# A change to a kernel

A Trainium2 kernel in raw Bass. Each change is traced through the code before it is run; then its result is given, and at the end why.

## The inputs

From the reference program:

~~~python
D_MODEL = 1024
BATCH = 1
SEQ = 512
DEPTH = 2
CHUNK = 64
N_MIXERS = 2
N_A = (DEPTH + 1) // 2
N_B = DEPTH // 2
D_RNN = D_MODEL
RG_BLOCKS = 4
RG_BW = D_RNN // RG_BLOCKS
CONV_W = 4
RG_C = 8.0
SB_HEADS = 16
SB_HEAD_DIM = D_MODEL // SB_HEADS
Q_BLOCK = 128
D_FF = int(math.ceil(8 * D_MODEL / 3 / 256) * 256)
RMS_EPS = 1e-6
DEPTH_2 = 1
GRID_W = 64
HEAD_DIM = 64
NA_HEADS = 8
NA_KH_MAX = 8
NA_KW = 16
NA_QBLK = 16
NA_BAND = 2 * NA_KW
NA_W = NA_HEADS * HEAD_DIM
GQA_HEADS = 8
GQA_KV_HEADS = 2
GQA_QBLK = 128
ROPE_THETA = 10000.0
GQA_Q_W = GQA_HEADS * HEAD_DIM
GQA_KV_W = GQA_KV_HEADS * HEAD_DIM
MEM_TOKENS = 256
MEM_HEADS = 4
MEM_HEAD_DIM = 128
MEM_W = MEM_HEADS * MEM_HEAD_DIM
N_BRANCH = 3
BRANCH_WIDTH = 512
GATE_W = N_BRANCH * D_MODEL
IN_W = 3 * NA_W + GQA_Q_W + 2 * GQA_KV_W + MEM_W + GATE_W
N_EXPERTS = 16
EC_CAPACITY_FACTOR = 2
D_FF_EXPERT = 1024
LN_EPS = 1e-5
DN_ALPHA = (2 * DEPTH_2) ** 0.25
DN_BETA = (8 * DEPTH_2) ** -0.25
NEG_INF = -1e30
def setup_inputs(seed=0):
    out = dict(first_inputs(seed))
    for name, value in second_inputs(seed + 1).items():
        if name != "x":
            out[name + "_2"] = value
    return out
def setup_inputs(seed=0):
    import zlib
    import numpy as np
    out = dict(_drawn_inputs(seed))
    spreads = {}
    factors = {'norm_mix_g': 2.92,
     'a_b_r': 8.0,
     'a_b_i': 8.0,
     'b_gate_2': 8.0,
     'na_rpb_2': 29.273,
     'gqa_q_gain_2': 8.0,
     'gqa_k_gain_2': 8.0,
     'ln2_b_2': 2.75}
    for name, (base, spread) in spreads.items():
        noise = np.random.default_rng([zlib.crc32(name.encode()), seed]).standard_normal(out[name].shape)
        drawn = base * np.exp(spread * noise) if base else spread * noise
        out[name] = __import__('jax').numpy.asarray(drawn.astype(out[name].dtype))
    for name, factor in factors.items():
        out[name] = (out[name] * factor).astype(out[name].dtype)
    return out
~~~

## The kernel

This version passes the check below. Parts that the changes do not touch are left out, as marked.

~~~python
import math
from collections import namedtuple
from contextlib import ExitStack
import numpy as np
import concourse.bass as bass
from concourse import mybir
F = mybir.dt.float32
R = mybir.dt.float32r
B16 = mybir.dt.bfloat16
ALU = mybir.AluOpType
ACT = mybir.ActivationFunctionType
AX = mybir.AxisListType
T = 512
D = 1024
DC = 8
FF = 2816
FH = 11
# ... lines 18 to 20 left out
NRAW = 6
# ... lines 22 to 27 stand in the diff
NRING = 16
# ... lines 29 to 40 left out
NVEC = _at
# ... lines 42 to 48 left out
NORMS = (("gmix", 0), ("gffn", 0), ("gmix", 8), ("gffn", 8), ("gfin", 0))
# ... lines 50 to 52 left out
class Signal:
    def __init__(self, sem, known, step=1):
        self.sem, self.known, self.step, self.n, self.at = sem, known, step, 0, {}
    def did(self, *event):
        self.n += self.step
        self.at[event] = self.n
        return self.sem, self.step
    def also(self, *event):
        self.at[event] = self.n
    def __call__(self, *event):
        return self.sem, self.known[event] if self.known is not None else 1
Group = namedtuple("Group", "units total n rhs fresh k0")
Part = namedtuple("Part", "u first tiles ends")
class Order:
    def __init__(self):
# ... lines 68 to 74 stand in the diff
        b = self.free.pop(0)
        self.bank[key], self.before[key] = b, self.freed.get(b)
    def release(self, key, signal, *event):
        b = self.bank[key]
        assert b not in self.free
        self.freed[b] = (signal, event)
        self.free.append(b)
    def only(self, *which):
        self.free = list(which)
    def unit(self, name, idx, tiles):
        self.units.append((name, idx, tiles))
        return len(self.units) - 1
    def group(self, key, units, rhs, fresh=False, n=T, k0=0):
        parts = [u if isinstance(u, Part) else Part(self.unit(*u), 0, u[2], True) for u in units]
        self.groups[key] = Group(parts, sum(p.tiles for p in parts), n, rhs, fresh, k0)
        self.claim(*key)
    def tiles(self, key, k0, k1):
        g, k = self.groups[key], 0
# ... lines 93 to 100 stand in the diff
        self.group(key, units, rhs, fresh, n, k0)
        self.tiles(key, 0, self.groups[key].total)
    def lin_steps(self, key, units, rhs, done, fresh=False, n=T, size=4):
        self.group(key, units, rhs, fresh, n)
        total = self.groups[key].total
        for k in range(0, total, size):
            self.tiles(key, k, min(k + size, total))
            if k + size >= total:
                done()
# ... lines 110 to 115 stand in the diff
            next(gen, None)
def finish(gen):
    for _ in gen:
        pass
def rglru_order(o):
    def x(c):
        o.lin(("x", c), [("win", (8 + c,), 8)], "h")
    def x_scaled(c):
        o.add("x_scaled", c)
        o.release(("x", c), "scaled", "x", c)
# ... lines 126 to 132 stand in the diff
        o.add("gates", n, u)
# ... lines 134 to 148 left out
    def out(c, last):
# ... lines 150 to 157 stand in the diff
    halves = [("win", (8, slice(None), slice(4 * i, 4 * i + 4)), 4) for i in range(2)]
    o.group(("x", 0), halves, "h", True)
# ... lines 160 to 272 left out
    o.release(("rs", n), "root", "rs", n)
# ... lines 274 to 301 stand in the diff
            for i in range(3):
# ... lines 303 to 356 left out
        o.freed[b] = ("soft", ("t", DC - 1, b // 3))
    o.only(0, 1, 2, 3, 4, 5, 6, 7)
# ... lines 359 to 377 stand in the diff
            halves()
            o.tiles(key, 1, 8)
        else:
            key = ("out", 1, c, "last")
            o.lin(key, [Part(u, c % 4 // 2, 1, c % 4 == 2)], "o", fresh=c == 0, k0=DC - 1)
# ... lines 383 to 390 stand in the diff
    o.claim("mask2")
# ... lines 392 to 403 left out
        o.bank[key], o.before[key] = b, obank[b]
# ... lines 405 to 410 left out
    def gate(g, d, size=4):
# ... lines 412 to 416 left out
    def branch(g, d, size=4):
# ... lines 418 to 423 left out
    def branches(g, size=4):
# ... lines 425 to 438 left out
        units = [(g, u) for g in groups for u in range(g["n"])]
# ... lines 440 to 460 left out
    def rope(name, tile, size=4):
# ... lines 462 to 489 left out
    for h in range(4):
# ... lines 491 to 496 left out
        o.release(("mk", h), "scaled", "mk", h)
    for t in range(2):
# ... lines 499 to 505 stand in the diff
# ... lines 506 to 636 left out
        o.freed[b] = obank[b]
# ... lines 638 to 646 left out
# ... lines 647 to 653 stand in the diff
def experts_order(o, us):
# ... lines 655 to 781 left out
        for half in range(2):
# ... lines 783 to 855 left out
    for half in range(2):
        for c in range(0, DC, 2):
            o.add("out", half, c)
def whole_order():
# ... lines 860 to 864 left out
# ... lines 865 to 870 stand in the diff
    S = {}
    with ExitStack() as ctx:
        def sb(name, shape, dt=F, cx=None):
            return (cx or ctx).enter_context(nc.sbuf_tensor(name, shape, dt))
        def signal(name, step=1):
            S[name] = Signal(ctx.enter_context(nc.semaphore("s_" + name)), plan[name] if plan is not None else None, step)
            return S[name]
        PS = ctx.enter_context(nc.psum_tensor("PS", [128, 8, 512], F))
        X = sb("X", [128, DC, T])
# ... lines 880 to 885 left out
        SM = sb("SM", [128, 16])
# ... lines 887 to 889 left out
        RS = sb("RS", [128, T], F, dense)
# ... lines 891 to 893 left out
        HH = sb("HH", [128, DC, T], R, dense)
        HL = sb("HL", [128, DC, T], R, dense)
        RAW = [sb(f"RAW{i}", [128, 1024], F, dense) for i in range(NLATE)]
# ... lines 897 to 900 left out
        WH = [sb(f"WH{i}", [128, 1024], R, dense) for i in range(NSPL)]
        WL = [sb(f"WL{i}", [128, 1024], R, dense) for i in range(NSPL)]
        GX = sb("GX", [128, 2, T], F, dense)
        ph = ExitStack()
# ... lines 905 to 917 left out
        WM = sb("WM", [128, T], R, pa)
        pa.close()
# ... lines 920 to 925 stand in the diff
            ML[l] = sb(f"ML{l}", [128, FH, T], R, ph)
# ... lines 927 to 932 stand in the diff
        OL = sb("OL", [128, DC, T], R, ph)
        QK = [sb(f"QK{i}", [128, 3, T], F, ph) for i in range(2)]
# ... lines 935 to 939 left out
        ph = ExitStack()
        YP = [sb(f"YP{i}", [128, 2, 4, T], R, ph) for i in range(2)]
        ACC = sb("ACC", [128, DC, T], F, ph)
# ... lines 943 to 957 left out
        PG = [sb(f"PG{i}", [128, T], F, pg) for i in range(4)]
# ... lines 959 to 961 left out
        NV, BI = [None] * 2, [None] * 2
# ... lines 963 to 973 left out
        GH = sb("GH", [128, DC, T], R, ph)
        GL = sb("GL", [128, DC, T], R, ph)
# ... lines 976 to 996 left out
        PE = sb("PE", [128, 4, 256], R, px)
        HG = [sb("HG", [128, 512], F, px)[:, :], C[:, CST["ones"] + 2048:CST["ones"] + 2560]]
        HT = [t.rearrange("p (c n) -> p c n", n=128) for t in HG]
        late = [sb(f"SL{i}", [128, 2048], F, px) for i in (15, 10, 11)]
# ... lines 1001 to 1010 left out
        SL = early + late + once + x_slots
# ... lines 1012 to 1014 left out
        SD = sb("SD", [128, 3, 4], F, px)
# ... lines 1016 to 1020 left out
        d_raw = [signal(f"d_raw{i}", 16) for i in range(NRAW)]
# ... lines 1022 to 1025 left out
        lin, red, att, tr, ex = (signal(n) for n in ("lin", "red", "att", "tr", "ex"))
        whs, hi, sq, root, gate, soft, prob, turn, silu, yout, xnat, lnx = (signal(n) for n in (
            "whs", "hi", "sq", "root", "gate", "soft", "prob", "turn", "silu", "yout", "xnat", "lnx"))
        wlo, summed, lo, rsv, scaled, conv, xup, turned, stick, smax, masked, gated, roped, route, xs, mul, ln = (
# ... lines 1030 to 1035 stand in the diff
            return C[:, CST[n] + a:CST[n] + a + w]
# ... lines 1037 to 1044 left out
        RQ = {f"q{c}": AF[:, 8 * (c % 2):8 * (c % 2) + 8] for c in range(4)}
        ROPE = {"k": (KS[:, 0, :], KS[:, 1, :])}
        for c in range(4):
            ROPE[f"q{c}"] = YP[1][:, 0, c, :], YP[1][:, 1, c, :]
# ... lines 1049 to 1056 stand in the diff
            return PS[:, o.bank[key], :]
# ... lines 1058 to 1065 left out
        def freed(*key):
            name, event = o.before[key]
            return S[name](*event)
# ... lines 1069 to 1083 left out
        where.update((i, j) for j, i in enumerate(ring))
        issue = ring[:NEARLY] + [SPARE[0][0]] + ring[NEARLY:NEARLY + 2] + [SPARE[1][0], SPARE[2][0]] + ring[NEARLY + 2:]
        turns = [where[i] for i in range(len(SL))]
        for i in range(len(SL), len(loads)):
            while i > spare.get(turns[0], i):
                turns.pop(0)
            where[i] = turns.pop(0)
            turns.append(where[i])
# ... lines 1092 to 1104 stand in the diff
                    src = src.rearrange("c p n -> p c n")
                elif by_k or name == "wout" and isinstance(idx[0], slice):
                    src = src.rearrange("c p a n -> p c a n")
# ... lines 1108 to 1114 stand in the diff
                    e.wait_ge(*lin(*o.last(("br", 0, DC - 1))))
                elif n == 7:
                    e.wait_ge(*lo("g", DC - 1))
# ... lines 1118 to 1142 left out
                else:
                    dst = SL[j][:, :].rearrange("p (e f n) -> p e f n", e=2, f=2)
# ... lines 1145 to 1152 left out
        def pool_program(e):
# ... lines 1154 to 1156 left out
                e.memset(XB[i][:, 0:4], 0.0).then_inc(*pool.did("pad", i))
# ... lines 1158 to 1163 stand in the diff
                    e.tensor_tensor(RI[p][:, 1, :], RI[p][:, 1, :], XC[2 * (n % 2) + p][:, :], ALU.mult).then_inc(
# ... lines 1165 to 1203 left out
                elif kind == "x_turn":
                    tb, = a
                    e.wait_ge(*tr("xt", tb, 1))
                    e.wait_ge(*hi("xh", tb))
                    e.tensor_tensor(XL[:, tb, :], XF[:, tb, :], XH[:, tb, :].bitcast(F), ALU.subtract).then_inc(
                        *xnl.did(tb))
                elif kind == "branch" and a[0] == 1:
# ... lines 1211 to 1220 stand in the diff
                e.wait_ge(*sa(n, c - 1))
                e.tensor_tensor(SA[:, :], SA[:, :], SQ[:, c % 2, :], ALU.add).then_inc(*sa.did(n, c))
        def x_ready(e, n, c):
            if n == 0:
                e.wait_ge(*d_x[c]())
            else:
# ... lines 1227 to 1237 stand in the diff
            e.wait_ge(*smax("m", *key))
            e.activation(P, Sc, ACT.Exp, bias=SM[:, 4 * k + 1:4 * k + 2], scale=scale,
                         accum_out=SM[:, 4 * k + 2:4 * k + 3]).then_inc(*prob.did(*key))
        def act_turn(e, key, dst, n):
            e.wait_ge(*tr(*key))
            e.activation(dst, bank(*key)[:, 0:128 * n].rearrange("p (j q) -> p j q", j=n), ACT.Copy).then_inc(
                *turn.did(*key))
        def act_program(e):
            for c in range(DC):
                e.dma_start(X[:, c, :], I["x"][:, c, :]).then_inc(*d_x[c].did())
            for kind, *a in o.steps:
# ... lines 1249 to 1252 left out
                elif kind == "high":
                    n, c = a
                    name, i = NORMS[n]
# ... lines 1256 to 1266 stand in the diff
                    for c in range(DC):
                        e.activation(S0[:, c, :], X[:, c, :], ACT.Square).then_inc(*sq.did(0, c))
                    e.activation(SM[:, 0:1], vec("eps", 0), ACT.Sqrt).then_inc(*gate.did("lam", 3))
# ... lines 1270 to 1323 left out
                elif kind == "gelu":
                    n, = a
                    for p in range(2):
                        e.wait_ge(*scaled("gt", 2 * n + p))
                        e.activation(GG[p][:, :], GG[p][:, :], ACT.Gelu_apprx_tanh).then_inc(*gate.did("gelu", n, p))
                elif kind == "scan_out":
                    n, *ps = a
                    for p in ps or range(2):
                        e.wait_ge(*conv("y", n, p))
# ... lines 1333 to 1340 stand in the diff
                elif kind == "scores":
                    c, _ = a
# ... lines 1343 to 1539 left out
                elif kind == "out" and a[1] % 4 == 0:
                    half, c = a
                    e.wait_ge(*tr("ot", half, c))
                    for y in range(2):
                        e.activation(X[:, c + y, 256 * half:256 * half + 256], bank("ot", half, c)[:, 256 * y:256 * y + 256],
                                     ACT.Identity, bias=vec("l2b", c + y), scale=vec("l2g", c + y)).then_inc(
                            *lnx.did("out", half, c + y))
                    if half and c == 4:
                        for z in (0, 4):
                            e.wait_ge(*lnx("out", 1, z + 1))
                            e.dma_start(OUT[z:z + 2, :, 256:512].rearrange("c p n -> p c n"), X[:, z:z + 2, 256:512]).then_inc(
# ... lines 1551 to 1559 stand in the diff
        def dve_scaled(e, dst, src, done, event, m=1.0, r=None):
            r = RS[:, 0:T] if r is None else r
            e.wait_ge(*lin(*done))
            if m == 1.0:
                e.tensor_tensor(dst, src, r, ALU.mult).then_inc(*scaled.did(*event))
            else:
                e.scalar_tensor_tensor(out=dst, in0=src, scalar=m, in1=r, op0=ALU.mult, op1=ALU.mult).then_inc(
                    *scaled.did(*event))
# ... lines 1568 to 1580 left out
        def dve_program(e):
            for kind, *a in o.steps:
# ... lines 1583 to 1586 left out
# ... lines 1587 to 1596 stand in the diff
# ... lines 1597 to 1665 left out
                elif kind == "add_x":
# ... lines 1667 to 1669 left out
                    e.wait_ge(*lin(*o.last(key)))
                    if m == 1.0:
                        e.tensor_tensor(X[:, c, :], X[:, c, :], bank(*key), ALU.add).then_inc(*xup.did(*key))
                    else:
                        e.scalar_tensor_tensor(out=X[:, c, :], in0=bank(*key), scalar=m, in1=X[:, c, :], op0=ALU.mult,
# ... lines 1675 to 1687 stand in the diff
# ... lines 1688 to 1955 left out
                    e.tensor_reduce(m4, lg, AX.X, ALU.add).then_inc(*route.did("sum"))
# ... lines 1957 to 1994 left out
                    e.tensor_tensor(PQ[:, :], bank("pos")[:, 0:128], CH[:, :].bitcast(F), ALU.mult).then_inc(
                        *route.did("pq"))
# ... lines 1997 to 2058 left out
                elif kind == "out" and a[1] % 4:
                    half, c = a
                    e.wait_ge(*tr("ot", half, c))
                    for y in range(2):
                        e.tensor_scalar(X[:, c + y, 256 * half:256 * half + 256], bank("ot", half, c)[:, 256 * y:256 * y + 256],
                                        vec("l2g", c + y), vec("l2b", c + y), ALU.mult, ALU.add).then_inc(
                            *ln.did("out", half, c + y))
        def pe_tiles(e, key, k0, k1):
# ... lines 2067 to 2073 stand in the diff
                            e.wait_ge(*wlo("u", u))
                        if k == 0 and o.before[key]:
                            e.wait_ge(*freed(*key))
                        xh, xl = pe_operand(e, g, key, g.k0 + k)
# ... lines 2078 to 2081 left out
                        if t == nt - 1 and ends:
                            m.then_inc(*lin.did("u", u))
                            if k == g.total - 1:
                                lin.also("g", *key)
# ... lines 2086 to 2091 stand in the diff
                    e.wait_ge(*lo("h", {"x": 0, "g": 1 + 2 * key[1], "qkv": 2, "qm": 4}[key[0]], k))
                return HH[:, k, :], HL[:, k, :]
            if g.rhs == "y":
                if g.fresh:
                    e.wait_ge(*lo("y", k))
# ... lines 2097 to 2122 left out
        def pe_program(e):
# ... lines 2124 to 2129 stand in the diff
                        m = e.matmul(bank("warm0"), WM[:, 0:128], WM[:, :], start=True, stop=True)
# ... lines 2131 to 2141 left out
                        *red.did("rs", n))
# ... lines 2143 to 2149 stand in the diff
                            if o.before["ri", n, p, w]:
# ... lines 2151 to 2219 left out
                elif kind == "natural":
# ... lines 2221 to 2225 left out
                    else:
                        _, c, j = key
                        e.wait_ge(*scaled("nv", c))
                        pe_turn(e, key, [NB[:, cb, 128 * hf:128 * hf + 128] for cb in (2 * j, 2 * j + 1) for hf in range(2)])
                elif kind == "mv":
# ... lines 2231 to 2237 stand in the diff
                            mh, ml = (M[:, k, 128 * t:128 * t + 128] for M in (MMH, MML))
# ... lines 2239 to 2345 left out
                elif kind == "residual":
                    for tb in range(4):
                        for h in range(2):
                            if o.before["mix", tb, h]:
                                e.wait_ge(*freed("mix", tb, h))
                            for c in range(4):
                                if tb == 0:
                                    e.wait_ge(*xup("final", 4 * h + c))
                                e.matmul(bank("mix", tb, h)[:, 128 * c:128 * c + 128], rows(tb, h)[:, c, :], ident,
# ... lines 2355 to 2361 stand in the diff
                    for tb in tbs:
                        xh, xl = (G[:, k, 128 * tb:128 * tb + 128] for G in (GH, GL))
# ... lines 2364 to 2614 left out
    half = 32
# ... lines 2616 to 2623 left out
        st = np.clip(col - 8, 0, 48)
# ... lines 2625 to 2635 left out
    vec = np.zeros((128, NVEC), np.float32)
# ... lines 2637 to 2676 left out
        "wg": np.stack([_tiles(w) for w in f["ffn_w_gate"]]),
        "wu": np.stack([_tiles(w) for w in f["ffn_w_up"]]),
        "wd": np.stack([np.stack([_tiles(w[:1408]), _tiles(w[1408:])]) for w in wd]),
        "wqkv": _tiles(f["b_w_qkv"][0]),
        "wbo": _tiles(f["b_w_out"][0]),
# ... lines 2682 to 2705 left out
~~~

## The check

Each version is built for the chip and then run in the instruction-level simulator with its race detector on. The run must end, and the outputs must be finite and agree with the reference within bounds. A version can fail by a data race, a semaphore race, a deadlock, NaN or inf, wrong values, a read of memory that it has not written, or a refusal by the build. The simulator fills memory that was never written with NaN and refuses most reads of bytes that still belong to an earlier tile.

## Change 1, to the kernel above

~~~diff
--- before.py
+++ after.py
@@ -22,6 +22,8 @@
 NLATE = 4
 NSPL = 3
 AHEAD = 2
+HALVES = 2 * NSPL
+W11, T1, T3, W22, W21, T2, T4 = range(7)
 NE = 16
 CAP = 64
 NEARLY = 10
@@ -68,7 +70,7 @@
         self.steps, self.units, self.groups = [], [], {}
         self.bank, self.before = {}, {}
         self.free, self.freed = list(range(8)), {}
-        self.rounded, self.parted = set(), set()
+        self.rounded, self.parted, self.first_unit = set(), set(), {}
     def add(self, *step):
         self.steps.append(step)
     def claim(self, *key):
@@ -93,8 +95,8 @@
         for p in g.units:
             a, b = max(k, k0), min(k + p.tiles, k1)
             if a < b:
-                if a == k and p.first == 0 and p.u + AHEAD not in self.parted:
-                    self.add("split_low" if p.u + AHEAD in self.rounded else "split", p.u + AHEAD)
+                if a == k and p.first == 0:
+                    self.add("ahead", p.u)
                 self.add("mm", key, a, b)
             k += p.tiles
     def lin(self, key, units, rhs, fresh=False, n=T, k0=0):
@@ -110,6 +112,39 @@
             yield
     def last(self, key):
         return "g", *key
+    def size(self, u):
+        return 1 if self.units[u][0] == "st" else 2
+    def settle(self):
+        self.pos, p = [], 0
+        for u in range(len(self.units)):
+            p += p % self.size(u)
+            self.pos.append(p)
+            p += self.size(u)
+        steps, self.steps, v = self.steps, [], AHEAD
+        for s in steps:
+            if s[0] != "ahead":
+                self.steps.append(s)
+                continue
+            while v < len(self.units) and self.pos[v] + self.size(v) <= self.pos[s[1]] + HALVES:
+                self.split(v)
+                v += 1
+    def split(self, u):
+        name, idx, _ = self.units[u]
+        if name != "st":
+            if u not in self.parted:
+                self.add("split_low" if u in self.rounded else "split", u)
+            return
+        l, i, j = idx
+        if i % FH == 0 and j == W11:
+            self.add("sum", l, i, T1)
+            self.add("sum", l, i, T3)
+        self.add("split", u)
+        if j == T1:
+            self.add("sum", l, i, T2)
+        elif j == W21:
+            self.add("sum", l, i, T4)
+        elif j in (T2, T4) and (i + 1) % FH:
+            self.add("sum", l, i + 1, T1 if j == T2 else T3)
 def step(gen, n=1):
     for _ in range(n):
         if gen is not None:
@@ -126,7 +161,7 @@
     def gates(n):
         u = len(o.units)
         o.units.append(("wri", (n,), 8))
-        o.add("split", u + AHEAD)
+        o.add("ahead", u)
         for p in range(2):
             for w in range(2):
                 o.claim("ri", n, p, w)
@@ -150,8 +185,7 @@
         key = ("out", 0, c, "last") if last else ("out", 0, c)
         add_x(o, key, c)
         if last or c > 3:
-            o.add("high", 1, c)
-            o.add("low", 1, c)
+            normal(o, 1, c)
     o.claim("warm0")
     o.add("warm0")
     o.release(("warm0",), "red", "warm0")
@@ -274,28 +308,62 @@
 def add_x(o, key, c, mul=1.0):
     o.add("add_x", key, c, mul)
     o.release(key, "xup", *key)
+def normal(o, n, c):
+    o.add("high", n, c)
+    if n in (1, 3):
+        o.add("differ" if c < 4 else "combine", n, c % 4)
+    o.add("low", n, c)
+    if n in (1, 3) and c > 3:
+        o.add("combine_low", n, c % 4)
 def ffn_order(o, layer, norm):
+    def outputs(i):
+        o.add("outputs", layer, i)
+        for b in "cba":
+            o.release((b, layer, i), "scaled", b, layer, i)
     for half in range(2):
         for f in range(FH):
             i = half * FH + f
-            o.lin(("g", layer, i), [("wg", (layer, i), 8)], "h", fresh=i == 0)
-            o.group(("u", layer, i), [("wu", (layer, i), 8)], "h")
-            k = 6 if layer else 4
-            o.tiles(("u", layer, i), 0, k)
+            u = [o.unit("st", (layer, i, j), 4) for j in range(7)][0]
+            o.first_unit[layer, i] = u
+            three = sorted(o.free[:2]) + o.free[2:3]
+            for b, n in zip("abc", three):
+                o.free.remove(n)
+                o.bank[b, layer, i], o.before[b, layer, i] = n, o.freed.get(n)
+            def product(j, k0=0, k1=4):
+                if k0 == 0:
+                    o.add("ahead", u + j)
+                o.add("product", layer, i, j, k0, k1)
+            product(W11)
             if i == 0:
+                for j in (T1, T3, W22):
+                    product(j, 0, 3)
+                o.add("first", layer, i)
+                for j in (T1, T3, W22):
+                    product(j, 3, 4)
+                product(W21)
+                product(T2)
                 rest(o, norm - 1)
-            o.tiles(("u", layer, i), k, 8)
-            o.add("swiglu", layer, half, f)
-            o.release(("g", layer, i), "scaled", "g", layer, i)
-            o.release(("u", layer, i), "scaled", "u", layer, i)
+            else:
+                if f:
+                    outputs(i - 1)
+                product(T1)
+                o.add("first", layer, i)
+                product(T3)
+                if f:
+                    o.add("swiglu", layer, half, f - 1)
+                product(W22)
+                product(W21)
+                product(T2)
+            product(T4)
+        outputs(i)
+        o.add("swiglu", layer, half, f)
         for c in range(DC):
             key = ("d", layer, half, c)
             o.lin(key, [("wd", (layer, half, c, slice(None), slice(0, 6)), 6),
                         ("wd", (layer, half, c, slice(None), slice(6, 11)), 5)], ("m", layer, half), fresh=c == 0)
             add_x(o, key, c)
             if half == 1:
-                o.add("high", norm, c)
-                o.add("low", norm, c)
+                normal(o, norm, c)
 def sb_order(o):
     def project():
         for c in range(DC):
@@ -359,19 +427,13 @@
     added = []
     def halves():
         while added:
-            c = added.pop(0)
-            o.add("high", 3, c)
-            o.add("low", 3, c)
+            normal(o, 3, added.pop(0))
     for c in range(DC):
         key = ("out", 1, c)
         if c % 4 == 0:
             u = o.unit("wbo", (slice(c, c + 3, 2), slice(None), DC - 1), 2)
         if c == DC - 1:
-            o.group(key, [("wbo", (c,), 8)], "o")
-            u = len(o.units) - 1 + AHEAD
-            o.parted.add(u)
-            o.add("split_high", u)
-            o.tiles(key, 0, 8)
+            o.lin(key, [("wbo", (c,), 8)], "o")
         elif c % 2:
             o.group(key, [("wbo", (c,), 8)], "o")
             o.tiles(key, 0, 1)
@@ -383,8 +445,6 @@
         add_x(o, key, c)
         added.append(c)
     halves()
-    o.add("split_low", u)
-    o.awaited = u
 def mixer2_order(o):
     o.late = len(o.units)
     o.claim("mask")
@@ -499,7 +559,7 @@
         o.claim("mv", t)
     for j in range(4):
         u = o.unit("wmkv", (slice(4, 8), slice(None), slice(2 * j, 2 * j + 2)), 8)
-        o.add("split", u + AHEAD)
+        o.add("ahead", u)
         o.add("mv", j, u)
         if j > 1:
             step(kg, 1)
@@ -647,7 +707,7 @@
     us = []
     for k in range(DC):
         us.append(o.unit("w2o", (slice(None), slice(None), k), 8))
-        o.add("split", us[k] + AHEAD)
+        o.add("ahead", us[k])
         if k < 5:
             o.add("mix", k, us[k], range(4), (0, 1))
     return us
@@ -865,6 +925,7 @@
     us = mixer2_order(o)
     o.n_dense = len(o.units)
     experts_order(o, us)
+    o.settle()
     return o
 def program(nc, I, OUT, plan, stop=None):
     o = whole_order()
@@ -920,6 +981,7 @@
         TA = [sb(f"TA{i}", [128, 3, T], F, ph) for i in range(2)]
         ph.close()
         MH, ML, G1, S1, U1 = [None] * 2, [None] * 2, [None] * 2, [None] * 2, [None] * 2
+        SH, SO = [None] * 2, [None] * 2
         for l in range(2):
             ph = ExitStack()
             MH[l] = sb(f"MH{l}", [128, FH, T], R, ph)
@@ -927,6 +989,8 @@
             G1[l] = sb(f"G1{l}", [128, 2, T], F, ph)
             S1[l] = sb(f"S1{l}", [128, 2, T], F, ph)
             U1[l] = sb(f"U1{l}", [128, 2, T], F, ph)
+            SH[l] = sb(f"SH{l}", [128, 4, 3, 256], R, ph)
+            SO[l] = sb(f"SO{l}", [128, 4, 3, 256], R, ph)
             ph.close()
         ph = ExitStack()
         OH = sb("OH", [128, DC, T], R, ph)
@@ -1030,6 +1094,7 @@
             signal(n) for n in ("wlo", "summed", "lo", "rsv", "scaled", "conv", "xup", "turned", "stick", "smax",
                                 "masked", "gated", "roped", "route", "xs", "mul", "ln"))
         sa, pool, acc, xnl, back = (signal(n) for n in ("sa", "pool", "acc", "xnl", "back"))
+        wsum, differ, comb, kept = (signal(n) for n in ("wsum", "differ", "comb", "kept"))
         def vec(n, i=0):
             return V[:, VEC[n] + i:VEC[n] + i + 1]
         def cst(n, a=0, w=128):
@@ -1049,8 +1114,28 @@
         BEFORE = {"q0": "k", "q1": "q0", "q2": "q1", "q3": "q2"}
         NT = [t[:, :].rearrange("p (j n) -> p j n", n=128) for t in (ST, SA)]
         units, nu = o.units, len(o.units)
-        raw_of = [u % NRAW if u < o.late else (u - o.late) % NLATE for u in range(nu)]
-        user = [max((v for v in range(u) if raw_of[v] == raw_of[u]), default=None) for u in range(nu)]
+        fetch, fetch_of = [], {}
+        for u, (name, idx, nt) in enumerate(units):
+            if u == o.late:
+                late_fetch = len(fetch)
+            if name != "st":
+                fetch_of[u] = len(fetch)
+                fetch.append((u, name, idx, nt, u))
+            elif idx[2] == W11:
+                l, i, _ = idx
+                fetch_of["g", l, i], fetch_of["u", l, i] = len(fetch), len(fetch) + 1
+                fetch.append((("g", l, i), "wg", (l, i), 8, u + T4))
+                fetch.append((("u", l, i), "wu", (l, i), 8, u + T2))
+        raw_of = {f[0]: n % NRAW if n < late_fetch else (n - late_fetch) % NLATE for n, f in enumerate(fetch)}
+        before_in, last_by = [], {}
+        for f in fetch:
+            before_in.append(last_by.get(raw_of[f[0]]))
+            last_by[raw_of[f[0]]] = f[4]
+        held, holder = [], {}
+        for u in range(nu):
+            mine = [(o.pos[u] + x) % HALVES for x in range(o.size(u))]
+            held.append(sorted({holder[h] for h in mine if h in holder}))
+            holder.update((h, u) for h in mine)
         def rows(tb, h):
             return X[:, 4 * h:4 * h + 4, 128 * tb:128 * tb + 128]
         def bank(*key):
@@ -1092,13 +1177,23 @@
             issue.append(i)
         def slot(i):
             return where[i]
+        def split_slot(W, u):
+            h = o.pos[u] % HALVES
+            return W[h // 2][:, 512 * (h % 2):512 * (h % 2) + 512 * o.size(u)]
+        def weights(l, i, which):
+            g, up = (RAW[raw_of[m, l, i]] for m in "gu")
+            return {W11: g[:, 0:512], T2: g[:, 0:512], W21: g[:, 512:1024], T4: g[:, 512:1024], W22: up[:, 512:1024],
+                    T3: up[:, 0:512], T1: GX[:, i % 2, :]}[which]
+        def unscaled(u):
+            name, idx, nt = units[u]
+            return weights(*idx) if name == "st" else RAW[raw_of[u]][:, 0:nt * 128]
         def sp_program(e):
             e.dma_start(V[:, :], I["vec"]).then_inc(*d_vec.did())
-            for u, (name, idx, nt) in enumerate(units):
-                if u == 2:
+            for n, (u, name, idx, nt, _) in enumerate(fetch):
+                if n == 2:
                     e.wait_ge(*d_x[2]())
-                if user[u] is not None:
-                    e.wait_ge(*wlo("u", user[u]))
+                if before_in[n] is not None:
+                    e.wait_ge(*wlo("u", before_in[n]))
                 src = I[name][idx]
                 by_k = name == "wmkv" and len(idx) == 3
                 if name in ("wbo", "w2o") and len(idx) == 3 and isinstance(idx[2], int):
@@ -1108,7 +1203,7 @@
                 dst = RAW[raw_of[u]][:, 0:nt * 128]
                 dst = (dst.rearrange("p (c a b) -> p c a b", c=4, a=2) if by_k or name == "wout" and isinstance(idx[0], slice)
                        else dst.rearrange("p (a b) -> p a b", a=nt))
-                e.dma_start(dst, src).then_inc(*d_raw[raw_of[u]].did(u))
+                e.dma_start(dst, src).then_inc(*d_raw[raw_of[u]].did(*(u if isinstance(u, tuple) else (u,))))
             for n, i in enumerate(issue):
                 j, src = slot(i), loads[i]
                 if n == 0:
@@ -1158,6 +1253,20 @@
             for kind, *a in o.steps:
                 if kind == "high" and a[0]:
                     pool_norm(e, *a)
+                elif kind == "differ":
+                    n, m = a
+                    x_ready(e, n, m)
+                    e.tensor_tensor(S1[n // 2][:, m // 2, 256 * (m % 2):256 * (m % 2) + 256], X[:, m, 256:512], X[:, m, 0:256],
+                                    ALU.subtract).then_inc(*differ.did(n, m))
+                elif kind == "sum":
+                    pool_sum(e, *a)
+                elif kind == "outputs":
+                    l, i = a
+                    G, U = G1[l][:, i % 2, 256:512], U1[l][:, i % 2, :]
+                    e.wait_ge(*scaled("c", l, i))
+                    e.tensor_tensor(G, G, RS[:, 256:512], ALU.mult).then_inc(*pool.did("fg", l, i))
+                    e.wait_ge(*scaled("b", l, i))
+                    e.tensor_tensor(U, U, RS[:, :], ALU.mult).then_inc(*pool.did("fu", l, i))
                 elif kind == "sigmoid" and a[2] == 1:
                     n, p, _ = a
                     e.wait_ge(*gate("ri", n, p, 1))
@@ -1211,10 +1320,27 @@
                     _, d = a
                     e.wait_ge(*gated("br", 1, d))
                     e.tensor_tensor(ACC[:, d, :], ACC[:, d, :], GX[:, d % 2, :], ALU.add).then_inc(*acc.did(1, d))
+        def pool_sum(e, l, i, which):
+            u, W = o.first_unit[l, i], [weights(l, i, w) for w in range(7)]
+            if which == T1:
+                e.wait_ge(*d_raw[raw_of["g", l, i]]("g", l, i))
+                e.wait_ge(*d_raw[raw_of["u", l, i]]("u", l, i))
+                before = (l, i - 2) if i > 1 else (l - 1, 2 * FH + i - 2)
+                if before in o.first_unit:
+                    e.wait_ge(*wlo("u", o.first_unit[before] + T1))
+                e.tensor_tensor(W[T1], W[W11], RAW[raw_of["u", l, i]][:, 0:512], ALU.add).then_inc(*wsum.did(l, i, T1))
+            elif which == T3:
+                e.tensor_tensor(W[T3], RAW[raw_of["u", l, i]][:, 0:512], W[W22], ALU.add).then_inc(*wsum.did(l, i, T3))
+            elif which == T2:
+                e.wait_ge(*wlo("u", u + W11))
+                e.wait_ge(*wsum(l, i, T3))
+                e.tensor_tensor(W[T2], W[T3], W[W11], ALU.add).then_inc(*wsum.did(l, i, T2))
+            else:
+                e.wait_ge(*wlo("u", u + W21))
+                e.wait_ge(*wsum(l, i, T2))
+                e.tensor_tensor(W[T4], W[T2], W[W21], ALU.add).then_inc(*wsum.did(l, i, T4))
         def pool_norm(e, n, c):
             e.wait_ge(*sq(n, c))
-            if (n, c) == (3, 5):
-                e.wait_ge(*wlo("u", o.awaited))
             if c == 0:
                 e.tensor_copy(SA[:, :], SQ[:, 0, :]).then_inc(*sa.did(n, 0))
             else:
@@ -1227,11 +1353,18 @@
                 e.wait_ge(*xup(*((None, ("out", 0, c) if c > 3 else ("out", 0, c, "last"), ("d", 0, 1, c), ("out", 1, c) if c % 2 else ("out", 1, c, "last"),
                                   ("d", 1, 1, c))[n])))
         def act_split(e, u):
-            n = units[u][2] * 128
-            e.wait_ge(*d_raw[raw_of[u]](u))
-            if u >= NSPL:
-                e.wait_ge(*lin("u", u - NSPL))
-            e.activation(WH[u % NSPL][:, 0:n], RAW[raw_of[u]][:, 0:n], ACT.Copy).then_inc(*whs.did("u", u))
+            name, idx, nt = units[u]
+            n = nt * 128
+            if name != "st":
+                e.wait_ge(*d_raw[raw_of[u]](u))
+            elif idx[2] in (W11, W21, W22):
+                m = ("u" if idx[2] == W22 else "g", *idx[:2])
+                e.wait_ge(*d_raw[raw_of[m]](*m))
+            else:
+                e.wait_ge(*wsum(*idx))
+            for v in held[u]:
+                e.wait_ge(*lin("u", v))
+            e.activation(split_slot(WH, u)[:, 0:n], unscaled(u), ACT.Copy).then_inc(*whs.did("u", u))
         def act_softmax(e, key, P, Sc, k, scale, free):
             if free is not None:
                 e.wait_ge(*free)
@@ -1256,11 +1389,29 @@
                     x_ready(e, n, c)
                     if n + c == 0:
                         e.wait_ge(*d_vec())
-                    e.activation(HH[:, c, :], X[:, c, :], ACT.Copy, scale=vec(name, i + c)).then_inc(*hi.did("h", n, c))
+                    w = slice(0, 256 if n in (1, 3) and c < 4 else T)
+                    e.activation(HH[:, c, w], X[:, c, w], ACT.Copy, scale=vec(name, i + c)).then_inc(*hi.did("h", n, c))
                     if n:
                         if c >= 2:
                             e.wait_ge(*sa(n, c - 2))
                         e.activation(SQ[:, c % 2, :], X[:, c, :], ACT.Square).then_inc(*sq.did(n, c))
+                elif kind == "combine":
+                    n, m = a
+                    l, (name, i) = n // 2, NORMS[n]
+                    e.wait_ge(*differ(n, m))
+                    e.activation(SH[l][:, m, 2, :], S1[l][:, m // 2, 256 * (m % 2):256 * (m % 2) + 256], ACT.Copy,
+                                 scale=vec(name, i + m)).then_inc(*hi.did("s3", n, m))
+                    e.wait_ge(*comb("n2", n, m))
+                    e.activation(SH[l][:, m, 0:2, :].rearrange("p a n -> p (a n)"), G1[l][:, m % 2, :], ACT.Copy).then_inc(
+                        *hi.did("n52", n, m))
+                    e.wait_ge(*comb("n3", n, m))
+                    e.activation(HH[:, m, 256:512], U1[l][:, m % 2, 0:256], ACT.Copy).then_inc(*hi.did("n3", n, m))
+                elif kind == "first":
+                    l, i = a
+                    if i == 0:
+                        e.wait_ge(*lo("s", 1 + 2 * l, 3))
+                    e.wait_ge(*lin("u", o.first_unit[l, i] + W11))
+                    e.activation(S1[l][:, i % 2, 0:256], bank("a", l, i)[:, 0:256], ACT.Copy).then_inc(*kept.did(l, i))
                 elif kind == "squares":
                     e.dma_start(C[:, :], I["cst"]).then_inc(*d_cst.did("c"))
                     e.dma_start(WRT[:, :, :], I["wrt"]).then_inc(*d_cst.did())
@@ -1333,8 +1484,10 @@
                         e.activation(YH[:, 2 * n + p, :], TA[p][:, 1, :], ACT.Copy).then_inc(*hi.did("y", 2 * n + p))
                 elif kind == "swiglu":
                     l, half, f = a
-                    z, i = f % 2, half * FH + f
-                    e.wait_ge(*scaled("g", l, i))
+                    i = half * FH + f
+                    z = i % 2
+                    e.wait_ge(*scaled("a", l, i))
+                    e.wait_ge(*pool("fg", l, i))
                     e.activation(S1[l][:, z, :], G1[l][:, z, :], ACT.Silu).then_inc(*silu.did("f", l, i))
                     e.wait_ge(*mul("f", l, i))
                     e.activation(MH[l][:, f, :], U1[l][:, z, :], ACT.Copy).then_inc(*hi.did("m", l, half, f))
@@ -1551,9 +1704,9 @@
                                 *d_end.did(1, z))
         def dve_split(e, u):
             n = units[u][2] * 128
-            wh, wl, raw = WH[u % NSPL][:, 0:n], WL[u % NSPL][:, 0:n], RAW[raw_of[u]][:, 0:n]
+            wh, wl = (split_slot(W, u)[:, 0:n] for W in (WH, WL))
             e.wait_ge(*whs("u", u))
-            e.tensor_tensor(wl, raw, wh.bitcast(F), ALU.subtract).then_inc(*wlo.did("u", u))
+            e.tensor_tensor(wl, unscaled(u), wh.bitcast(F), ALU.subtract).then_inc(*wlo.did("u", u))
         def dve_low(e, dst, src, high, *event):
             e.wait_ge(*hi(*event))
             e.tensor_tensor(dst, src, high.bitcast(F), ALU.subtract).then_inc(*lo.did(*event))
@@ -1587,10 +1740,42 @@
                 elif kind == "low":
                     n, c = a
                     name, i = NORMS[n]
+                    w = slice(0, 256 if n in (1, 3) and c < 4 else T)
                     e.wait_ge(*hi("h", n, c))
-                    e.scalar_tensor_tensor(out=HL[:, c, :], in0=X[:, c, :], scalar=vec(name, i + c),
-                                           in1=HH[:, c, :].bitcast(F), op0=ALU.mult, op1=ALU.subtract).then_inc(
+                    e.scalar_tensor_tensor(out=HL[:, c, w], in0=X[:, c, w], scalar=vec(name, i + c),
+                                           in1=HH[:, c, w].bitcast(F), op0=ALU.mult, op1=ALU.subtract).then_inc(
                         *lo.did("h", n, c))
+                elif kind == "combine":
+                    n, m = a
+                    c, l, (name, i) = m + 4, n // 2, NORMS[n]
+                    gm, gc = vec(name, i + m), vec(name, i + c)
+                    n5, n2 = G1[l][:, m % 2, 0:256], G1[l][:, m % 2, 256:512]
+                    n3, x22 = U1[l][:, m % 2, 0:256], U1[l][:, m % 2, 256:512]
+                    x_ready(e, n, c)
+                    e.tensor_scalar(x22, X[:, c, 256:512], gc, None, ALU.mult).then_inc(*comb.did("x22", n, m))
+                    e.wait_ge(*comb("x22", n, m))
+                    e.scalar_tensor_tensor(out=n5, in0=X[:, m, 256:512], scalar=gm, in1=x22, op0=ALU.mult,
+                                           op1=ALU.subtract).then_inc(*comb.did("n5", n, m))
+                    e.wait_ge(*comb("n5", n, m))
+                    e.scalar_tensor_tensor(out=n2, in0=X[:, m, 0:256], scalar=gm, in1=n5, op0=ALU.mult,
+                                           op1=ALU.subtract).then_inc(*comb.did("n2", n, m))
+                    e.wait_ge(*comb("n2", n, m))
+                    e.scalar_tensor_tensor(out=n3, in0=X[:, c, 0:256], scalar=gc, in1=n2, op0=ALU.mult,
+                                           op1=ALU.subtract).then_inc(*comb.did("n3", n, m))
+                elif kind == "combine_low":
+                    n, m = a
+                    l, (name, i) = n // 2, NORMS[n]
+                    e.wait_ge(*hi("s3", n, m))
+                    e.scalar_tensor_tensor(out=SO[l][:, m, 2, :], in0=S1[l][:, m // 2, 256 * (m % 2):256 * (m % 2) + 256],
+                                           scalar=vec(name, i + m), in1=SH[l][:, m, 2, :].bitcast(F), op0=ALU.mult,
+                                           op1=ALU.subtract).then_inc(*comb.did("s3", n, m))
+                    e.wait_ge(*hi("n52", n, m))
+                    e.tensor_tensor(SO[l][:, m, 0:2, :].rearrange("p a n -> p (a n)"), G1[l][:, m % 2, :],
+                                    SH[l][:, m, 0:2, :].rearrange("p a n -> p (a n)").bitcast(F), ALU.subtract).then_inc(
+                        *comb.did("n52", n, m))
+                    e.wait_ge(*hi("n3", n, m))
+                    e.tensor_tensor(HL[:, m, 256:512], U1[l][:, m % 2, 0:256], HH[:, m, 256:512].bitcast(F),
+                                    ALU.subtract).then_inc(*lo.did("s", n, m))
                 elif kind == "squares":
                     for c in range(1, DC):
                         e.wait_ge(*sq(0, c))
@@ -1675,13 +1860,31 @@
                                                op1=ALU.add).then_inc(*xup.did(*key))
                 elif kind == "swiglu":
                     l, half, f = a
-                    z, i = f % 2, half * FH + f
-                    dve_scaled(e, G1[l][:, z, :], bank("g", l, i), o.last(("g", l, i)), ("g", l, i))
-                    dve_scaled(e, U1[l][:, z, :], bank("u", l, i), o.last(("u", l, i)), ("u", l, i))
-                    e.wait_ge(*scaled("u", l, i))
+                    i = half * FH + f
+                    z = i % 2
+                    e.wait_ge(*pool("fu", l, i))
                     e.wait_ge(*silu("f", l, i))
                     e.tensor_tensor(U1[l][:, z, :], U1[l][:, z, :], S1[l][:, z, :], ALU.mult).then_inc(*mul.did("f", l, i))
                     dve_low(e, ML[l][:, f, :], U1[l][:, z, :], MH[l][:, f, :], "m", l, half, f)
+                elif kind == "outputs":
+                    l, i = a
+                    G, U, P = (t[l][:, i % 2, :] for t in (G1, U1, S1))
+                    a_, b_, c_ = (o.bank[b, l, i] for b in "abc")
+                    two = "p (y n) -> p y n"
+                    e.wait_ge(*kept(l, i))
+                    e.wait_ge(*lin("u", o.first_unit[l, i] + T4))
+                    e.tensor_tensor(U[:, 0:256], PS[:, c_, 0:256], P[:, 0:256], ALU.subtract).then_inc(*comb.did("v", l, i))
+                    e.wait_ge(*comb("v", l, i))
+                    e.tensor_tensor(P.rearrange(two, y=2), PS[:, b_, :].rearrange(two, y=2),
+                                    U[:, 0:256].unsqueeze(1).to_broadcast([128, 2, 256]), ALU.add).then_inc(
+                        *comb.did("yz", l, i))
+                    e.wait_ge(*comb("yz", l, i))
+                    e.tensor_tensor(G[:, 256:512], PS[:, c_, 256:512], P[:, 256:512], ALU.subtract).then_inc(
+                        *scaled.did("c", l, i))
+                    e.tensor_tensor(U.rearrange(two, y=2), PS[:, a_:b_ + 1:b_ - a_, 256:512],
+                                    P[:, 0:256].unsqueeze(1).to_broadcast([128, 2, 256]), ALU.add).then_inc(
+                        *scaled.did("b", l, i))
+                    e.tensor_tensor(G[:, 0:256], PS[:, a_, 0:256], RS[:, 0:256], ALU.mult).then_inc(*scaled.did("a", l, i))
                 elif kind == "sb_consts":
                     e.tensor_copy(IB[:, 0:128], ident).then_inc(*stick.did("ident"))
                     e.tensor_copy(IB[:, 128:256], cst("nmask")).then_inc(*stick.did("consts"))
@@ -2067,7 +2270,7 @@
             g, k = o.groups[key], 0
             out = bank(*key)[:, 0:g.n]
             for u, first, nt, ends in g.units:
-                wh, wl = WH[u % NSPL], WL[u % NSPL]
+                wh, wl = split_slot(WH, u), split_slot(WL, u)
                 for t in range(nt):
                     if k0 <= k < k1:
                         if t == 0:
@@ -2086,6 +2289,32 @@
                         elif k == g.total - 1:
                             m.then_inc(*lin.did("g", *key))
                     k += 1
+        def pe_product(e, l, i, j, k0, k1):
+            n, u = 1 + 2 * l, o.first_unit[l, i] + j
+            b, x = {W11: ("a", 0), W21: ("a", 0), W22: ("a", 1), T1: ("b", 0), T3: ("b", 1), T2: ("c", 0), T4: ("c", 1)}[j]
+            out = bank(b, l, i)[:, 256 * x:256 * x + 256]
+            wh, wl = split_slot(WH, u), split_slot(WL, u)
+            if k0 == 0:
+                e.wait_ge(*wlo("u", u))
+                if j == W21:
+                    e.wait_ge(*kept(l, i))
+                elif j in (W11, T1, T2) and o.before[b, l, i]:
+                    e.wait_ge(*freed(b, l, i))
+            for k in range(k0, k1):
+                if i == 0:
+                    e.wait_ge(*(lo("h", n, k) if j == W11 else lo("h", n, 4 + k) if j in (W21, T4) else lo("s", n, k)))
+                if j in (T1, T2, T3):
+                    s = {T1: 0, T2: 1, T3: 2}[j]
+                    xh, xl = SH[l][:, k, s, :], SO[l][:, k, s, :]
+                else:
+                    c, t = {W11: (k, 0), W22: (k, 256), W21: (4 + k, 0), T4: (4 + k, 256)}[j]
+                    xh, xl = HH[:, c, t:t + 256], HL[:, c, t:t + 256]
+                w = slice(128 * k, 128 * k + 128)
+                e.matmul(out, wh[:, w], xh, start=j in (W11, T1, T2) and k == 0, stop=False, skip_group_check=True)
+                e.matmul(out, wh[:, w], xl, start=False, stop=False, skip_group_check=True)
+                m = e.matmul(out, wl[:, w], xh, start=False, stop=k == 3, skip_group_check=True)
+                if k == 3:
+                    m.then_inc(*lin.did("u", u))
         def pe_operand(e, g, key, k):
             if g.rhs == "h":
                 if g.fresh:
@@ -2124,6 +2353,8 @@
             for kind, *a in o.steps:
                 if kind == "mm":
                     pe_tiles(e, *a)
+                elif kind == "product":
+                    pe_product(e, *a)
                 elif kind == "warm0":
                     e.wait_ge(*pool("warm"))
                     for i in range(NWARM):
@@ -2143,7 +2374,7 @@
                 elif kind == "gates":
                     n, u = a
                     e.wait_ge(*wlo("u", u))
-                    wh, wl = WH[u % NSPL], WL[u % NSPL]
+                    wh, wl = split_slot(WH, u), split_slot(WL, u)
                     for p in range(2):
                         for w in range(2):
                             out = bank("ri", n, p, w)
@@ -2231,7 +2462,7 @@
                     j, u = a
                     e.wait_ge(*wlo("u", u))
                     for k in (2 * j, 2 * j + 1):
-                        wh, wl = (W[u % NSPL][:, :].rearrange("p (c a b) -> p a c b", c=4, a=2)[:, k % 2] for W in (WH, WL))
+                        wh, wl = (split_slot(W, u).rearrange("p (c a b) -> p a c b", c=4, a=2)[:, k % 2] for W in (WH, WL))
                         for t in range(2):
                             if k == 0 and o.before["mv", t]:
                                 e.wait_ge(*freed("mv", t))
@@ -2355,7 +2586,7 @@
                                          start=c == 0, stop=False, is_transpose=True, skip_group_check=True)
                 elif kind == "mix":
                     k, u, tbs, halves = a
-                    wh, wl = WH[u % NSPL], WL[u % NSPL]
+                    wh, wl = split_slot(WH, u), split_slot(WL, u)
                     if tbs[0] == 0:
                         e.wait_ge(*wlo("u", u))
                         e.wait_ge(*lo("g", k))
~~~

### Trace

1. Hunks in order.
- Constants: `HALVES = 6`, product ids W11..T4 = 0..6.
- `Order`: `first_unit`, `ahead` steps, `size`, `settle`, `split`; half-slot positions `pos`, new `sum` steps.
- `gates`, `mv`, `mix`: `split` becomes `ahead`.
- `normal`: adds `differ`, `combine`, `combine_low` for norms 1 and 3.
- `ffn_order`: seven `st` units per i, banks a, b, c, steps `product`, `first`, `outputs`.
- `sb_order`: `split_high`, `split_low`, `awaited` removed, with the Pool wait at (3, 5).
- New SBUF SH, SO; signals wsum, differ, comb, kept.
- `fetch`, `before_in`, `held`, `split_slot`, `weights`: RAW, GX, WH, WL.
- Engine programs for Pool, ACT, DVE and PE.

2. Space. SH and SO are 4·3·256·4 = 12 KiB each. The FFN phase grows from 44 + 12 = 56 KiB to 80 KiB per partition. The sizes of the other phases are left out, so no total can be formed.

3. `settle`. Take unit u at pos p. At `ahead(u+j)`, units are split while pos[v]+1 ≤ p+j+6, so up to u+j+5. Before `product(W11, i)` the splits reach T2 of i. At `ahead(T1)` T4 of i is split, and at `ahead(T3)` W11 of i+1.
- Split T2 waits `wsum(T2)`, which waits `wlo(u+W11)`, an earlier step.
- `held` for unit v is v−6. Split T4 (u+6) waits `lin("u", u)`, and `product(W11)` precedes it in the steps.
- For i = 0, `ahead(T3)` splits u+7, held by T1 (u+1), whose `lin` fires only at `product(T1, 3, 4)`, a later step. Does that close a cycle? That product waits `lo("s", n, 3)`, issued earlier. `ahead(W22)` splits u+8, held by T3. `product(W22, 0, 3)` needs `wlo(u+3)`, split earlier. ACT blocks at split u+7 until T1 k=3, which PE reaches without `kept`, since only W21 waits for it. ACT then does split u+8 and `first`, and PE goes on to W21. DVE's splits u+7 and u+8 follow ACT. No cycle.

4. `sum`. The order on Pool is T1, T3 for i, then T2 (after split T1), T4 (after split W21), then T1(i+1) after split T2 and T3(i+1) after split T4.
- T1 reads `g[:, 0:512]` and `up[:, 0:512]` after both `d_raw` waits and writes GX[i%2] after `wlo` of T1 at i−2.
- T3 overwrites `up[:, 0:512]` in place, after T1's read on the same engine and the same partitions. No semaphore lies between the two. It is a write after a read in program order, where each core serves its own partitions.
- T2 overwrites `g[:, 0:512]`, waiting `wlo(u+W11)` and `wsum(T3)`; the latter count covers T1.
- T4 overwrites `g[:, 512:]` after `wlo(u+W21)`.
- Release of g is `wlo(u+T4)`, the last DVE split. Release of up is `wlo(u+T2)`, which implies `wsum(T2)`, the last Pool read of up, and the earlier splits of T3 and W22. Both close.
- The sum T1(i+1) waits on DMAs whose RAW slot was held six fetches earlier, by long-finished units.

5. PSUM flags. Bank a: W11 has `start` at k=0, clearing the bank's bits. W22 writes columns 256:512 without start and overwrites on clear bits. W21 accumulates on 0:256. Bank b: T1 starts, T3 overwrites the other half, and in the interleaved i = 0 order T1's k=0 still comes first. Bank c: T2 starts, then T4. This is the idiom that the Trainium skill's page "PSUM — Partial Sum Buffer" allows: one first matmul per bank, with groups on disjoint columns.

6. `first`. ACT reads `bank("a")[:, 0:256]` after `lin(u+W11)`. PE writes bank a again in W21 and in W22. `pe_product` has `if j == W21: e.wait_ge(*kept(l, i))`, and for W22 only `wlo("u", u)`.
- For i > 0 the steps are: `ahead(T1)`, T1, `first`, `ahead(T3)`, T3, `swiglu`, `ahead(W22)`, W22. W22's `wlo(u+3)` comes from a split issued at the previous i's `ahead`, long before `first` in ACT's order. So nothing orders `first` before W22's writes to `bank a[:, 256:512]`. Only PE's time on T1 and T3, 24 matmuls, lies between.
- For i = 0 it is tighter. `product(W22, 0, 3)` comes before `first`, and `product(W22, 3, 4)` after it. By step 3, ACT issues `first` right after split u+8, which waits for `lin` of T3, fired at T3 k=3. PE's next three matmuls are W22 k=3 into bank a. The Copy of split u+8 takes a few hundred ns, comparable with those three matmuls, so the ACT read falls close to them, with no semaphore in either direction. ACT has waited for `lin` only up to T3, and PE has not yet waited for `kept`.
- The same page states that a TensorE write and a ScalarE read on one bank × quadrant collide even on disjoint columns. Both cover all 128 partitions. This pair is unordered on every schedule: a bank conflict, first at layer 0, i = 0.

7. Algebra. With A11, A21 the gate halves and A12, A22 the up halves, T1 = A11+A12, T3 = A12+A22, T2 = A11+A12+A22, T4 = T2+A21.
- Operands: n5 = x12−x22, n2 = x11−x12+x22, n3 = x21−n2, s3 = x12−x11, where x12 is chunk m at late tokens.
- v = T2·n2 − A11x11; y = v + T1·n5; z = v + T3·s3.
- U late = T1·n5 + T2·n2 − A11x11 + T3·s3, where P[0:256] = y and b = bank b: U = (a[256:], b[256:]) + y. Expanding, the x11 terms give (T2−A11−T3) = 0, x12 gives (T1−T2+T3) = A12, and x22 gives (T2−T1) = A22. Correct.
- U early = A22·n3 + y. x21 gives A22, x11 gives (−A22+T2−A11) = A12, x12 gives (A22+T1−T2) = 0, and x22 gives 0. Correct.
- G late = T4·x22 − z. x22 gives A21, x12 gives (T2−T3) = A11, and x11 gives −(T2−A11−T3) = 0. Correct.

8. `outputs`. `kept` and `lin(T4)` precede all PSUM reads, and each DVE instruction has one PSUM input. `sorted` makes the stride `b_ - a_` positive. The write of U after the read of `U[:, 0:256]` follows `comb("yz")`. ACT's Silu overwrites S1[z] after `scaled("a")`, whose count covers the reads of P. `first(i)` writes S1[i%2]; ACT has already waited for `mul(i−2)`. For i = 0 it waits `lo("s", n, 3)`, after the last read of the `differ` data. G[0:256] reads RS; the RS wait in `rest` is left out.

9. `combine` buffers. `combine(m+2)` rewrites G1 and U1 slot m%2 after DVE's `combine_low(m)`, which waited `hi("n52")` and `hi("n3")`. SH, SO and S1 alias earlier-phase memory. `differ` waits only `x_ready(n, m)`; the phase layouts are left out, so that aliasing cannot be judged. The removed `awaited` wait held Pool for a split moved out of order, and that reordering is gone too.

10. Weighing. The deadlock suspicion of step 3 closes, the flags and the algebra hold, and space is unknown. The ACT read of bank a in `first` against W22's matmuls into the same bank has no ordering on any schedule and is met at layer 0, i = 0. The forecast is a data race by PSUM bank conflict. A pass remains possible if conflicts are tracked only on overlapping bytes.

Verdict before the run: it fails with a data race (chance of passing: 30 in 100).

### Result

The version failed with a data race.

~~~text
PsumBankConflict: PSUM bank conflict (core 0): Activation READ(PS) and the earlier PE WRITE(PS) both use PSUM bank 6, partitions 0-31, and nothing orders them: the earlier instruction is PE instruction #742 and engine Activation is only synchronized with PE instructions through #739.
Prior Instruction I-9743 :  PE Matmult out=[dt.float32@PS_set+3328:[[4096, 128], [1, 256]]] in=[dt.float32r@HH_set+1792:[[4096, 128], [1, 256]], dt.float32r@WL1_set+896:[[1024, 128], [1, 128]]] start_tensor_calc=False stop_tensor_calc=True tile_size=(128, 128) tile_position=(0, 0)  update:S[s_lin]++1
Current Instruction I-2385 : ACT Activation wait:S[s_lin]>=46 out=[dt.float32@S10_set:[[1024, 128], [1, 256]]] in=[dt.float32@PS_set+3072:[[4096, 128], [1, 256]], 0, 1, 0] func=ActivationFunctionType.Copy  update:S[s_kept]++1
~~~

## Trying a fix

Step 6 found this fault. Prior #742 is the last matmul of `W22` at k = 3: `HH` offset 1792 is chunk 3, token 256, and `PS` offset 3328 is bank 6, column 256. The `first` Copy reads offset 3072 and is ordered only through #739, three matmuls earlier. `first` must wait for `W22`.

~~~diff
--- before.py
+++ after.py
@@ -1411,5 +1411,5 @@
                     if i == 0:
                         e.wait_ge(*lo("s", 1 + 2 * l, 3))
-                    e.wait_ge(*lin("u", o.first_unit[l, i] + W11))
+                    e.wait_ge(*lin("u", o.first_unit[l, i] + W22))
                     e.activation(S1[l][:, i % 2, 0:256], bank("a", l, i)[:, 0:256], ACT.Copy).then_inc(*kept.did(l, i))
                 elif kind == "squares":
~~~

The Copy now follows every `W11` and `W22` matmul into bank a, and `W21` still waits for `kept`, so both sides are ordered. The risk is a deadlock. The splits of `T1`, `T3` and `W22` precede `first` on ACT and on DVE, and PE needs `kept` only at `W21`, so none should arise. Making `W22` wait for `kept` instead would block i = 0. The aliasing of `SH`, `SO` and `S1` stays unproven and could hide a second fault. Chance of passing: 75 in 100.

The patched version passed the check.

The passing run confirms the cause and that moving the wait to `W22` builds no deadlock; a chip was not tried. The patch cures the fault: every `W11` and `W22` write now precedes the read, and `W21` still waits for `kept`, at i > 0 as well. It gives up the overlap of `first` with `W22`, and for i > 0 with `T1` and `T3` too. The forecast's deadlock for the other placement was not run.

## Why change 1 failed

The deciding rule comes from the Trainium skill's page "PSUM — Partial Sum Buffer", and the message agrees: two engines must be kept apart per bank × quadrant, disjoint columns included. Before the change, `g` and `u` each had a bank of their own, and DVE read it only after `lin(*o.last(key))`, the end of the whole group; neither bank was read midway.

A chip would be harmed whenever the two accesses overlap in time: that page reports status 1004 and wrong read data.

The trace in hindsight. Step 6 decided it, naming the reported pair: `first` against W22's k = 3, with ACT synchronized through T3.

Some statements are false or too general, none touching the finding. Step 3, "`held` for unit v is v−6": the first six `st` units at i = 0 and i = 11 follow two-half units. Step 6, "the previous i's `ahead`": at i = 11 the split of u+3 comes from the last `wd` unit's `ahead`. Steps 3 and 4 overlook the last i of each half (10 and 21): two-half `wd` units follow there, so from `ahead(T3)` on the splits fall short of u+j+5, and `(i + 1) % FH` leaves out the sums T1(i+1) and T3(i+1). Its list of steps for i > 0 has a `swiglu` that i = 11 lacks, since `if f` leaves it out there. Step 6, "for W22 only `wlo("u", u)`": at i = 0 W22 also waits for `lo("s", n, k)`, which does not order it against `first`.

Step 10's doubt is settled: conflicts are tracked by bank and quadrant. The i > 0 instance was not reported; the patched version's wait for W22's `lin` closes it too. Steps 2, 8 and 9 met left-out lines: the build accepted the space, and the check reported no fault from the aliasing. Step 6's timing was a guess.

To carry over. When several matmul groups share one PSUM bank and another engine reads part of it midway, check that every other matmul into that bank × quadrant, including those on other columns, either ends before the read, which waits for it, or waits for the read. After adding such a wait, recheck the step order for a cycle.
